# A change to a kernel

A Trainium2 kernel in Tile. Each change is traced through the code before it is run; then its result is given, and at the end why.

## The inputs

From the reference program:

~~~python
D_MODEL = 1024
BATCH = 1
SEQ = 256
DEPTH = 2
GRID_W = 64
CTX_LEN = 256
D_FF = 2816
CONV_WIDTH = 31
CONV_PAD = (CONV_WIDTH - 1) // 2
N_Q_HEADS = 16
N_KV_HEADS = 4
HEAD_DIM = 64
WINDOW = 128
BLOCK = 128
ROPE_BASE = 10000.0
NORM_EPS = 1e-6
N_MOD = 9
N_CONV_LAYERS = (DEPTH + 1) // 2
N_ATTN_LAYERS = DEPTH // 2
Q_DIM = N_Q_HEADS * HEAD_DIM
KV_DIM = N_KV_HEADS * HEAD_DIM
kernel_name = "hybrid_conv_swa_macaron_prefix_trunk"
_drawn_inputs = setup_inputs
def setup_inputs(seed: int = 0) -> dict:
    key = jax.random.key(seed)
    ks = jax.random.split(key, 32)
    f32 = jnp.float32
    def nrm(k, shape, s):
        return jax.random.normal(k, shape, f32) * s
    D, F = D_MODEL, D_FF
    NC, NA = N_CONV_LAYERS, N_ATTN_LAYERS
    return {
        "x": nrm(ks[0], (BATCH, SEQ, D), 1.0),
        "c": nrm(ks[1], (BATCH, D), 1.0),
        "ctx": nrm(ks[2], (BATCH, CTX_LEN, D), 1.0),
        "c_ctx": nrm(ks[3], (D,), 1.0),
        "norm_g": 1.0 + nrm(ks[4], (DEPTH, 3, D), 0.05),
        "ada_w": nrm(ks[5], (DEPTH, D, N_MOD * D), D ** -0.5),
        "ada_b": nrm(ks[6], (DEPTH, N_MOD * D), 0.02),
        "ffn1_wi": nrm(ks[7], (DEPTH, D, 2 * F), D ** -0.5),
        "ffn1_wo": nrm(ks[8], (DEPTH, F, D), F ** -0.5),
        "ffn2_wi": nrm(ks[9], (DEPTH, D, 2 * F), D ** -0.5),
        "ffn2_wo": nrm(ks[10], (DEPTH, F, D), F ** -0.5),
        "conv_pw1_w": nrm(ks[11], (NC, D, 2 * D), D ** -0.5),
        "conv_pw1_b": nrm(ks[12], (NC, 2 * D), 0.02),
        "conv_dw_w": nrm(ks[13], (NC, CONV_WIDTH, D), CONV_WIDTH ** -0.5),
        "conv_dw_b": nrm(ks[14], (NC, D), 0.02),
        "conv_ln_g": 1.0 + nrm(ks[15], (NC, D), 0.05),
        "conv_ln_b": nrm(ks[16], (NC, D), 0.02),
        "conv_pw2_w": nrm(ks[17], (NC, D, D), D ** -0.5),
        "conv_pw2_b": nrm(ks[18], (NC, D), 0.02),
        "attn_w_qkv": nrm(ks[19], (NA, D, Q_DIM + 2 * KV_DIM), D ** -0.5),
        "attn_w_o": nrm(ks[20], (NA, Q_DIM, D), Q_DIM ** -0.5),
        "attn_sink": nrm(ks[21], (NA, N_Q_HEADS), 1.0),
        "final_g": 1.0 + nrm(ks[22], (D,), 0.05),
    }
def setup_inputs(seed=0):
    import zlib
    import numpy as np
    out = dict(_drawn_inputs(seed))
    spreads = {}
    factors = {'conv_pw1_b': 8.0,
     'conv_dw_b': 5.915,
     'conv_ln_g': 2.692,
     'conv_ln_b': 7.995,
     'conv_pw2_b': 4.608,
     'attn_sink': 24.715}
    for name, (base, spread) in spreads.items():
        noise = np.random.default_rng([zlib.crc32(name.encode()), seed]).standard_normal(out[name].shape)
        drawn = base * np.exp(spread * noise) if base else spread * noise
        out[name] = __import__('jax').numpy.asarray(drawn.astype(out[name].dtype))
    for name, factor in factors.items():
        out[name] = (out[name] * factor).astype(out[name].dtype)
    return out
~~~

## The kernel

This version passes the check below. Parts that the changes do not touch are left out, as marked.

~~~python
from contextlib import ExitStack
from itertools import chain
import numpy as np
import concourse.bass as bass
import concourse.tile as tile
from concourse import mybir
from concourse.masks import make_identity
from concourse._compat import with_exitstack
F32 = mybir.dt.float32
F32R = mybir.dt.float32r
BF16 = mybir.dt.bfloat16
AF = mybir.ActivationFunctionType
ALU = mybir.AluOpType
P = 128
D = 1024
CT = D // P
T = 256
NFF = 22
GROUPS = ((0, 8), (8, 15), (15, 22))
CW = 31
UW = T + CW - 1
EPS = 1e-6
# ... lines 23 to 40 stand in the diff
        "x505 A4 X3 x606 N3 E5 C2 x604 D0 O0 A5 X4 x606 N4 e6 C3 L0 A6 X5 x702 N5 E6 C4 h0 x703 D1 O1 A7 X6 x702 N6 "
        "C5 L0 x703 A8 X7 x703 N7 C6 h0 x703 D2 O2 A9 X8 W00 N8 e7 C7 A10 X9 W01 N9 E7 C8 W02 D3 O3 A11 X10 W10 N10 "
        "C9 L0 W11 A12 X11 W03 N11 C10 h0 W12 D4 O4 A13 X12 W04 N12 C11 f0 W13 A14 X13 W14 N13 C12 W20 D5 O5 A15 X14 "
# ... lines 44 to 50 stand in the diff
QP = range(6)
SEQ = ("c1 g00 g10 c1 g20 c2 g01 g11 g21 c1 w12 x00 y00 w1 x01 y01 w5 x10 q0 x11 y10 w2 y11 d0 q1 a0 w1 r0 d1 b0 "
       "s00 r1 V00 s10 V10 h0 u00 R0 R1 u10 w8 n00 a1 o00 n01 s20 b1 o01 V20 h1 n02 u20 m10 a2 o02 m11 b2 h2 s01 "
       "Z01 c1 m12 a3 m20 b3 h3 s11 z11 c2 f4 m21 m22 s21 z21 a4 m30 b4 h4 m31 m32 a5 m40 b5 h5 m41 m42 a6 m50 b6 "
       "h6 L4 m51 m52 a7 m60 b7 h7 m61 m62 m70 m71 m72")
NQ = 34
# ... lines 57 to 70 stand in the diff
CTX = slice(T, 2 * T)
SL = (LAT, CTX)
O_ADAB = 0
O_NG = O_ADAB + 144
O_PW1B = O_NG + 48
O_DWW = O_PW1B + 16
O_DWB = O_DWW + CT * CW
O_LNG = O_DWB + 8
O_LNB = O_LNG + 8
O_PW2B = O_LNB + 8
O_FG = O_PW2B + 8
O_CC = O_FG + 8
O_DWBP = O_CC + 16
N_PAR = O_DWBP + len(PC) * PH
@with_exitstack
def trunk(ctx, tc, a, out):
    nc = tc.nc
    const = ctx.enter_context(tc.tile_pool(name="const", bufs=1))
    rawp = ctx.enter_context(tc.tile_pool(name="rawp", bufs=2))
    hip = ctx.enter_context(tc.tile_pool(name="hip", bufs=4))
    lop = ctx.enter_context(tc.tile_pool(name="lop", bufs=4))
    adap = ctx.enter_context(tc.tile_pool(name="adap", bufs=3))
    work = ctx.enter_context(tc.tile_pool(name="work", bufs=2))
    small = ctx.enter_context(tc.tile_pool(name="small", bufs=2))
    hp = ctx.enter_context(tc.tile_pool(name="hp", bufs=1))
    mp = ctx.enter_context(tc.tile_pool(name="mp", bufs=1))
    ps = ctx.enter_context(tc.tile_pool(name="ps", bufs=5, space=bass.MemoryType.PSUM))
    pv = ctx.enter_context(tc.tile_pool(name="pv", bufs=1, space=bass.MemoryType.PSUM))
    pn = ctx.enter_context(tc.tile_pool(name="pn", bufs=2, space=bass.MemoryType.PSUM))
    par = const.tile([P, N_PAR], F32, name="par")
# ... lines 101 to 104 left out
    srow = const.tile([P, 2, D], F32, name="srow")
    junk = const.tile([P, D], BF16, name="junk")
# ... lines 107 to 116 left out
    nc.sync.dma_start(out=par, in_=a["par"])
    make_identity(nc, ident)
    nc.vector.memset(ones, 1.0)
    nc.vector.memset(k1024, 1.0 / D)
# ... lines 121 to 123 left out
    def pcol(off, i):
        return par[:, off + i:off + i + 1]
# ... lines 126 to 130 left out
    def fetch(n):
        while len(raws) < min(n, len(stream)):
# ... lines 133 to 135 left out
            raws.append(raw)
    def load_half(q):
        i = len(got) if q == 0 else len(got) - 1
        ap, sz, eng = stream[i]
        if q == 0:
            fetch(i + 1)
            got.append((hip.tile([P, 2048], F32R, tag="hi", name="hi"), lop.tile([P, 2048], F32R, tag="lo", name="lo")))
        raw, (hi, lo) = raws[i], got[i]
        h = sz // 2
        nc.scalar.activation(out=hi[:, q * h:(q + 1) * h], in_=raw[:, q * h:(q + 1) * h], func=AF.Copy)
        m = h if eng is nc.vector else h // 2
        for z in range(q * h, (q + 1) * h, m):
            eng.tensor_tensor(out=lo[:, z:z + m], in0=raw[:, z:z + m], in1=hi.bitcast(F32)[:, z:z + m], op=ALU.subtract)
        if q:
            raws[i] = None
            fetch(i + 2)
    def load(n):
        while len(got) < min(n, len(stream)):
# ... lines 154 to 158 left out
            hi = hip.tile([P, 2048], F32R, tag="hi", name="hi")
            lo = lop.tile([P, 2048], F32R, tag="lo", name="lo")
            hf = hi.bitcast(F32)
            h = sz // (4 if i >= len(stream) - NQ else 2)
            m = h if eng is nc.vector else sz // 4
            for q in range(0, sz, h):
                w = h
                nc.scalar.activation(out=hi[:, q:q + w], in_=raw[:, q:q + w], func=AF.Copy)
                for z in range(q, q + w, m):
                    e = min(z + m, q + w)
                    eng.tensor_tensor(out=lo[:, z:e], in0=raw[:, z:e], in1=hf[:, z:e], op=ALU.subtract)
            got.append((hi, lo))
# ... lines 171 to 174 left out
        load(i + 1 + ahead)
        b = got[i]
        got[i] = None
        return b
    def add(aps, pool=()):
        for k, (ap, sz) in enumerate(aps):
            stream.append((ap, sz, nc.gpsimd if k in pool else nc.vector))
    def add_ffn(l, w, pool):
        aps = []
        for gi, (lo_, hi_) in enumerate(GROUPS):
            aps += [(a[f"wi{w}_{l}"][j], 2048) for j in range(lo_, hi_)]
            aps += [(a[f"wo{w}_{l}_{gi}"][cp], 2 * (hi_ - lo_) * P) for cp in range(4)]
        add(aps, pool)
# ... lines 188 to 194 stand in the diff
    add([(a["qkv"][i], 2048) for i in range(6)], QP)
    add([(a["wo"][i], 2048) for i in range(4)], range(3))
    add_ffn(1, 2, EDGE[2:])
    def mm3(o, wh, wl, xh, xl, first, last):
        nc.tensor.matmul(o, wh, xh, start=first, stop=False)
        nc.tensor.matmul(o, wh, xl, start=False, stop=False)
        return nc.tensor.matmul(o, wl, xh, start=False, stop=last)
    def split(src, hi, lo, hif):
        i_ = nc.scalar.activation(out=hi, in_=src, func=AF.Copy)
        return i_, nc.vector.tensor_tensor(out=lo, in0=src, in1=hif, op=ALU.subtract)
    todo = [(0, t) for t in range(16, 72)] + [(1, t) for t in range(72)]
    LATONLY = set((1, t) for t in range(40, 72))
    done = [0]
    def ada(n):
        for _ in range(n):
# ... lines 210 to 213 left out
            wt = adap.tile([P, D], F32, tag="adaw", name="adaw")
            nc.sync.dma_start(out=wt, in_=a[f"adaT{l}"][t])
            for s in range(1 if (l, t) in LATONLY else 2):
                nc.vector.tensor_tensor_reduce(
                    out=junk, in0=wt, in1=srow[:, s, :], scale=1.0, scalar=pcol(O_ADAB, 72 * l + t),
                    op0=ALU.mult, op1=ALU.add, accum_out=cols[l][:, t, s:s + 1])
# ... lines 220 to 224 left out
    def accum(s, c, tail=False):
        if c == 0:
            nc.scalar.activation(out=acc[s], in_=X[:, c, SL[s]], func=AF.Square)
        else:
            sq = work.tile([P, T], F32, tag="sq", name="sq")
# ... lines 230 to 232 left out
            nc.vector.tensor_tensor(out=acc[s], in0=acc[s], in1=sq, op=ALU.add)
    def bcast(cl, dst):
        dg = small.tile([P, 2, P], F32, tag="dg", name="dg")
        for b in range(2):
            nc.vector.tensor_scalar(out=dg[:, b], in0=ident, scalar1=cl[:, b:b + 1], scalar2=None, op0=ALU.mult)
        return nc.tensor.matmul(dst[:, 0:2 * P], ones, dg.rearrange("p b k -> p (b k)"), start=True, stop=True)
    powed = [None]
    def rstd_root(s, sq=None):
        parts = [acc[s]] if sq is None else [acc[s], sq]
# ... lines 242 to 246 left out
    def root_of(pc):
        v = small.tile([P, 2], F32, tag="v", name="v")
        nc.vector.tensor_scalar(out=v, in0=pc[:, 0:2], scalar1=EPS, scalar2=None, op0=ALU.add)
# ... lines 250 to 252 left out
    def rstd(s, sq=None, r=None):
        r = rstd_root(s, sq) if r is None else r
        R = pn.tile([P, 512], F32, tag="pn", name="pn")
        bcast(r, R)
        return R
    coef = {}
    def coefs(l, i):
        if (l, i) not in coef:
            ada_until(l, 24 * i + 16)
            A = small.tile([P, CT, 2], F32, tag="A", name="A")
            ns = 1 if (l, i) == (1, 2) else 2
            for s in range(ns):
                nc.vector.scalar_tensor_tensor(
                    out=A[:, :, s], in0=cols[l][:, 24 * i + 8:24 * i + 16, s], scalar=1.0,
                    in1=par[:, O_NG + 24 * l + 8 * i:O_NG + 24 * l + 8 * i + 8], op0=ALU.add, op1=ALU.mult)
            coef[l, i] = A
        return coef[l, i]
    def norm(s, l, i, r=None):
        coefs(l, i)
        with tc.high_priority(offset=HP):
            R = rstd(s) if r is None else r
            for c in range(CT):
                modulate(s, c, l, i, R[:, :T])
    def modulate_a(s, c, l, i, R, two=0):
# ... lines 277 to 298 left out
    XG = []
    def ffn(l, i, streams, pre_ctx, mid, per_block, begun=None, later=None):
# ... lines 301 to 316 left out
        def glu(blk, kk, sl, inter):
            hi, lo = blk
# ... lines 319 to 334 left out
        def glu_end(g, u, kk, sl):
            n = sl.stop - sl.start
            sg = work.tile([P, 512], F32, tag="sg", name="sg")
            nc.scalar.activation(out=sg[:, :n], in_=g[:, :n], func=AF.Silu)
            mt = work.tile([P, 512], F32, tag="mt", name="mt")
            nc.vector.tensor_tensor(out=mt[:, :n], in0=sg[:, :n], in1=u[:, :n], op=ALU.mult)
            order[0] = split(mt[:, :n], MH[:, kk, sl], ML[:, kk, sl], MHf[:, kk, sl])[1]
        def outp(blk, n, cp, sl, gate, last):
            nonlocal fin
            hi, lo = blk
            w_ = sl.stop - sl.start
            for cc in range(2):
                c = 2 * cp + cc
                o_ = ps.tile([P, 512], F32, tag="ps", name="o")
# ... lines 349 to 351 left out
                for s in streams:
                    if SL[s].start >= sl.start and SL[s].stop <= sl.stop:
                        order[0] = residual(s, c, o_[:, SL[s].start - sl.start:SL[s].stop - sl.start], gate[:, c, s:s + 1])
                        if last:
                            fin = accum(s, c, len(streams) == 1)
                            if len(streams) == 1:
                                if c % 4 == 0:
                                    XG.append(adap.tile([P, 4, T], F32, tag="adaw", name="XG"))
# ... lines 360 to 408 left out
    R0 = work.tile([P, 2, T], F32, tag="mt", name="R0")
    sel = const.tile([P, 2], F32, name="sel")
    A0 = small.tile([P, CT, 2], F32, tag="A", name="A")
    coef[0, 0] = A0
    b1 = const.tile([P, CT], F32, name="b1")
# ... lines 414 to 417 left out
        for _ in range(n):
            nc.tensor.matmul(gu[2][1][:, 0:P], ones, ident, start=True, stop=True)
    def load_chunk():
        j = len(chunks)
        if j in (0, 2, 6):
            big.append(mp.tile([P, 2, CT, 256], F32, tag=("mh", "ml", None, "mh")[j // 2], name="ch"))
# ... lines 424 to 444 left out
        asb = work.tile([P, 512], F32, tag="sg", name="asb")
# ... lines 446 to 464 left out
    def first_mm(c, k, z=(0, 3)):
        hi, lo = hb[k]
# ... lines 467 to 472 left out
    with tc.manual_schedule(engines=MS):
# ... lines 474 to 477 left out
        for q in (2, 3):
            nc.vector.tensor_tensor(out=sel, in0=sel, in1=ident[:, 32 * q:32 * q + 2], op=ALU.add)
# ... lines 480 to 483 left out
        xx = [(hip, lop)[s].tile([P, CT, T], F32, tag=("hi", "lo")[s], name="xx") for s in range(2)]
        rs = [const.tile([P, 2], F32, name=f"r{s}") for s in range(2)]
        def squares(v):
# ... lines 487 to 490 left out
            nc.vector.tensor_tensor(out=z[:, c + 2:c + 4], in0=xs[:, 2:], in1=xs[:, 2:], op=ALU.mult)
            nc.vector.tensor_tensor(out=z[:, c:c + 2], in0=z[:, c:c + 2], in1=z[:, c + 2:c + 4], op=ALU.add)
# ... lines 493 to 501 left out
        def root(s):
            r = rs[s]
            nc.vector.tensor_reduce(out=r, in_=pc[:, 4 * s:4 * s + 4].rearrange("p (b h) -> p b h", h=2),
                                    axis=mybir.AxisListType.X, op=ALU.add)
            nc.gpsimd.tensor_tensor(out=r, in0=r, in1=nhalf[:, 0:2], op=ALU.pow)
        dgs = []
        def diag(s):
            dgs.append(small.tile([P, 2, P], F32, tag="dg", name="dg"))
            nc.vector.tensor_tensor(out=dgs[s], in0=ident[:, None, :].to_broadcast([P, 2, P]),
                                    in1=rs[s][:, :, None].to_broadcast([P, 2, P]), op=ALU.mult)
        def spread(s):
            nc.tensor.matmul(gu[2][0][:, SL[s]], ones, dgs[s].rearrange("p b k -> p (b k)"), start=True, stop=True)
        def keep(s):
            nc.scalar.activation(out=R0[:, s], in_=gu[2][0][:, SL[s]], func=AF.Copy)
        def fetch0(v):
            i, z = v // 10, v % 10
            if z == 0:
                if i == 2:
                    raws.append([adap.tile([P, 2, 512], F32, tag="adaw", name="rawz") for _ in range(2)])
                else:
                    t = rawp.tile([P, 2048], F32, tag="raw", name="raw")
                    raws.append([by_kt(t)[:, q] for q in range(2)])
            nc.sync.dma_start(out=raws[i][z], in_=by_kt(stream[i][0])[:, z])
        def split0(k, v):
            i, z = v // 10, v % 10
            if z == 0 and k == "s":
                got.append((hip.tile([P, 2048], F32R, tag="hi", name="hi"), lop.tile([P, 2048], F32R, tag="lo", name="lo")))
                hb.append(got[i])
                used[0] += 1
            hi, lo = (by_kt(t)[:, z] for t in hb[i])
            hf = by_kt(hb[i][0].bitcast(F32))[:, z]
            raw = raws[i][z]
            if k == "s":
                nc.scalar.activation(out=hi, in_=raw, func=AF.Copy)
                return
            for q in (0, 1) if k in "zZ" else ((0,) if k in "uU" else (1,)):
                eng = nc.vector if k in "zuv" else nc.gpsimd
                eng.tensor_tensor(out=lo[:, q], in0=raw[:, q], in1=hf[:, q], op=ALU.subtract)
            if z == 1:
                got[i] = None
        ops = {"x": squares, "y": sums, "q": root, "d": diag, "r": spread, "R": keep, "s": lambda v: split0("s", v), **{k: (lambda v, k=k: split0(k, v)) for k in "zuvZUV"}, "w": warm, "a": cols_a, "b": cols_b, "h": modulate2,
               "m": lambda v: first_mm(v // 10, v % 10), "f": fetch, "g": fetch0,
               "n": lambda v: first_mm(v // 10, v % 10, (0, 2)), "o": lambda v: first_mm(v // 10, v % 10, (2, 3)), "c": lambda v: [load_chunk() for _ in range(v)],
               "L": load}
        for t in SEQ.split():
            ops[t[0]](int(t[1:]))
        pc = xx = None
        nc.sync.dma_start(out=srow[:, 0, :], in_=a["c"].broadcast_to([P, D]))
        nc.sync.dma_start(out=srow[:, 1, :], in_=a["cctx"].broadcast_to([P, D]))
        nc.sync.dma_start(out=sink, in_=a["sink"].broadcast_to([P, 16]))
        nc.scalar.activation(out=srow, in_=srow, func=AF.Silu)
        nc.vector.tensor_scalar(out=sink8, in0=sink, scalar1=8.0, scalar2=None, op0=ALU.mult)
    chunks = big = hb = None
    ffn(0, 0, (0, 1), pre_ctx=None, mid=lambda: norm(0, 0, 1), per_block=lambda: ada(2 + (done[0] < 6)), begun=gu)
    Dt = mp.tile([P, CT, 2 * T], F32, tag="mh", name="Dt")
    U = mp.tile([P, CT, max(2 * UW, 2 * PH * UQ)], F32, tag="ml", name="U")
# ... lines 558 to 565 stand in the diff
        for kt in kts:
            for blk, u, g in cs:
                hi, lo = blk
# ... lines 569 to 588 stand in the diff
                q = slice(SL[s].start - sl.start, SL[s].stop - sl.start)
                nc.vector.scalar_tensor_tensor(out=UV[:, c, s, 15:15 + T], in0=u[:, q], scalar=pcol(O_PW1B, c), in1=sg[:, q],
                                               op0=ALU.add, op1=ALU.mult)
    def wk(c, k):
        return pcol(O_DWW, c * CW + k)
    def dview(c, a_, b_):
        return Dt[:, c, a_ * T:b_ * T].rearrange("p (s t) -> p s t", t=T)
    lag = []
    def stats(c, a_, b_):
        q = slice(a_ * T, b_ * T)
        d = Dt[:, c, q]
        if c == 0:
            nc.vector.tensor_copy(out=S1, in_=d)
            nc.scalar.activation(out=accj, in_=d, func=AF.Square)
            return
        nc.vector.tensor_tensor(out=S1[:, q], in0=S1[:, q], in1=d, op=ALU.add)
        sq = work.tile([P, 512], F32, tag="sg", name="sqj")
        nc.scalar.activation(out=sq[:, q], in_=d, func=AF.Square)
        lag.append([LAG, lambda: nc.vector.tensor_tensor(out=accj[:, q], in0=accj[:, q], in1=sq[:, q], op=ALU.add)])
# ... lines 608 to 613 left out
    def taps_v(c, a_, b_, ks=0):
        At = pv.tile([P, 512], F32, tag="pv", name="A").rearrange("p (s t) -> p s t", t=T)
        def src(k, z=slice(a_, b_)):
            return UV[:, c, z, k:k + T]
        def taps(k0, k1, z=slice(a_, b_)):
            for k in range(k0, k1):
                d = At[:, z]
                if k == 0:
                    nc.vector.tensor_scalar(out=d, in0=src(k, z), scalar1=wk(c, k), scalar2=None, op0=ALU.mult)
                else:
                    nc.vector.scalar_tensor_tensor(out=d, in0=src(k, z), scalar=wk(c, k), in1=d, op0=ALU.mult, op1=ALU.add)
                yield
        if ks:
            for s in range(2):
                yield from taps(0, ks, slice(s, s + 1))
        yield from taps(ks, CW)
        d, e = dview(c, a_, b_), At[:, a_:b_]
        ended.add(c)
        if c == 0:
            nc.vector.tensor_scalar(out=d, in0=e, scalar1=pcol(O_DWB, c), scalar2=None, op0=ALU.add)
            return
        nc.vector.scalar_tensor_tensor(out=d, in0=e, scalar=pcol(O_DWB, c), in1=K0[:, a_ * T:b_ * T].rearrange("p (s t) -> p s t", t=T),
                                       op0=ALU.add, op1=ALU.subtract)
        yield
        stats(c, a_, b_)
    def taps_p(c, a_, b_):
        def some(a_, b_, k0, k1):
            n = b_ - a_
            A_ = dview(c, a_, b_)
            if k0 == 1:
                nc.scalar.activation(out=A_, in_=UV[:, c, a_:b_, 0:T], func=AF.Identity, scale=wk(c, 0), bias=pcol(O_DWB, c))
            for k in range(k0, k1, 2):
                pr = adap.tile([P, 2, 2, T], F32, tag="adaw", name="pr")
                for q in range(2):
                    nc.scalar.activation(out=pr[:, q, :n], in_=UV[:, c, a_:b_, k + q:k + q + T], func=AF.Copy, scale=wk(c, k + q))
                for q in range(2):
                    nc.gpsimd.tensor_tensor(out=A_, in0=A_, in1=pr[:, q, :n], op=ALU.add)
                yield
        if KP:
            for s in range(a_, b_):
                yield from some(s, s + 1, 1, 1 + 2 * KP)
        yield from some(a_, b_, 1 + 2 * KP, CW)
        q = slice(a_ * T, b_ * T)
        nc.gpsimd.tensor_tensor(out=Dt[:, c, q], in0=Dt[:, c, q], in1=K0[:, q], op=ALU.subtract)
    class Queue:
        def __init__(self):
            self.gens = []
        def pump(self, n):
            while n > 0 and self.gens:
                try:
                    next(self.gens[0])
                    n -= 1
                    if self is qv:
                        step()
# ... lines 668 to 719 stand in the diff
        for z, o in ((S1[:, SL[s]], 0), (acc[s], 2)):
            for b in range(2):
                nc.tensor.matmul(pc[:, o + b:o + b + 1], z[:, b * P:(b + 1) * P], k1024, start=True, stop=True)
        return pc
    def ln_root(pc):
        m = small.tile([P, 2], F32, tag="mr", name="m")
        nc.vector.tensor_copy(out=m, in_=pc[:, 0:2])
        v = small.tile([P, 2], F32, tag="v", name="v")
        nc.vector.tensor_tensor(out=v, in0=m, in1=m, op=ALU.mult)
        nc.vector.scalar_tensor_tensor(out=v, in0=pc[:, 2:4], scalar=EPS, in1=v, op0=ALU.add, op1=ALU.subtract)
        r = small.tile([P, 2], F32, tag="r", name="r")
        nc.gpsimd.tensor_tensor(out=r, in0=v, in1=nhalf[:, 0:2], op=ALU.pow)
        return m, r
    def ln_scale(s, c, R):
        t2 = work.tile([P, T], F32, tag="t2", name="t2")
        nc.vector.tensor_tensor(out=t2, in0=Dt[:, c, SL[s]], in1=R[:, T:], op=ALU.subtract)
        nc.vector.tensor_tensor(out=t2, in0=t2, in1=R[:, :T], op=ALU.mult)
        y = work.tile([P, T], F32, tag="sq", name="sq")
        nc.scalar.activation(out=y, in_=t2, func=AF.Silu, scale=pcol(O_LNG, c), bias=pcol(O_LNB, c))
        nc.scalar.activation(out=HH[:, c, SL[s]], in_=y, func=AF.Copy)
        return y
    def ln_low(s, c, y):
        nc.vector.tensor_tensor(out=HL[:, c, SL[s]], in0=y, in1=HHf[:, c, SL[s]], op=ALU.subtract)
    def ln(s):
        with tc.high_priority(offset=HP):
            m, r = ln_root(ln_stat(s))
            R = pn.tile([P, 512], F32, tag="pn", name="pn")
            bcast(m, R[:, T:])
            bcast(r, R)
            for c in range(CT):
                ln_low(s, c, ln_scale(s, c, R))
    def proj(blk, cp, s, gate, bias):
        hi, lo = blk
        for cc in range(2):
            c = 2 * cp + cc
            o_ = ps.tile([P, 512], F32, tag="ps", name="o")
            for kt in range(CT):
                o = (cc * 8 + kt) * P
                mm3(o_[:, :T], hi[:, o:o + P], lo[:, o:o + P], HH[:, kt, SL[s]], HL[:, kt, SL[s]], kt == 0, kt == 7)
            if bias is None:
                residual(s, c, o_[:, :T], gate[:, c, s:s + 1])
            else:
                y = work.tile([P, 512], F32, tag="mt", name="y")[:, :T]
                nc.scalar.activation(out=y, in_=o_[:, :T], func=AF.Identity, bias=pcol(bias, c), scale=1.0)
# ... lines 764 to 770 stand in the diff
        return [ps.tile([P, 512], F32, tag="ps", name="ug") for _ in range(2)]
    def take():
        i = used[0]
        used[0] += 1
        b = got[i]
        got[i] = None
        return b
    load(used[0] + 2)
    with tc.manual_schedule(engines=MS):
        st = {}
        both = slice(0, 2 * T)
        def put(k, *v):
            st[k] = v[0] if len(v) == 1 else v
        def begin(c, sl):
            st["g", c] = [take() if sl != CTX else st.pop(("w", c)), *new_ug()]
# ... lines 786 to 792 left out
        def ctx_(c):
            begin(c, CTX)
            pw1_mm([st["g", c]], range(8), CTX)
        def full(c):
            begin(c, both)
            pw1_mm([st["g", c]], range(8), both)
        def end(c, sl):
            _, u, g = st.pop(("g", c))
            pw1_end(u, g, c, sl)
        def spot():
            R = st["R"] = pn.tile([P, 512], F32, tag="pn", name="pn")
            bcast(st.pop("r"), R)
# ... lines 805 to 807 left out
        def shift():
            while 0 not in ended:
                qv.pump(1)
            pk = pn.tile([P, 512], F32, tag="pn", name="pn")
            nc.tensor.matmul(pk, ones, Dt[:, 0, :], start=True, stop=True)
            nc.scalar.activation(out=K0, in_=pk, func=AF.Copy, scale=1.0 / P)
        def first_stats():
            nc.vector.tensor_tensor(out=Dt[:, 0, :], in0=Dt[:, 0, :], in1=K0, op=ALU.subtract)
            stats(0, 0, 2)
        def tap(c, n):
            gen = st.setdefault(("t", c), taps_t(c))
            for _ in range(n):
                next(gen, None)
        def closed():
            qv.pump(99)
            step(9)
        def root():
            st["m"], st["r"] = ln_root(st.pop("pc"))
            st["R"] = pn.tile([P, 512], F32, tag="pn", name="pn")
        ops = {
            "A": lat, "r": lambda _: put("r", rstd_root(1)), "B": lambda _: spot(),
# ... lines 829 to 837 stand in the diff
            "o": lambda c: ln_low(0, c, st.pop(("n", c)))}
        for t in SEQ2.split():
# ... lines 840 to 846 stand in the diff
    pb = [block(ahead=3 - k) for k in range(4)]
    for cp in range(4):
        proj(pb[cp], cp, 0, g2, O_PW2B)
    norm(0, 0, 2)
    for cp in range(4):
        proj(pb[cp], cp, 1, g2, O_PW2B)
    pb = None
    left = {}
    ffn(0, 2, (0, 1), pre_ctx=lambda: norm(1, 0, 2), mid=lambda: norm(0, 1, 0),
        per_block=lambda: ada(1 + (done[0] < 56)))
    ffn(1, 0, (0, 1), pre_ctx=lambda: norm(1, 1, 0), mid=None, per_block=lambda: ada(2), later=left)
    rest = {}
    def left_mm(c):
        o_ = rest[c] = ps.tile([P, 512], F32, tag="ps", name="o")
        (hi, lo), n = left["b"][c // 2 - 2], left["n"]
        for kk in range(n):
            o = (c % 2 * n + kk) * P
            mm3(o_[:, :T], hi[:, o:o + P], lo[:, o:o + P], left["H"][:, kk, CTX], left["L"][:, kk, CTX], kk == 0, kk == n - 1)
            yield
    def left_square(c):
        residual(1, c, rest.pop(c)[:, :T], left["g"][:, c, 1:2])
        rest["sq", c] = work.tile([P, T], F32, tag="sq", name="sq")
# ... lines 869 to 878 left out
    cs = work.tile([P, 512], F32, tag="sg", name="cs")
# ... lines 880 to 884 left out
    g2 = cols[1][:, 40:48, :]
# ... lines 886 to 888 left out
    def qkv_bank(k):
        QH, QL = qk
        QHf = QH.bitcast(F32)
        if k in (1, 3):
            z = slice(0, T) if k == 1 else slice(T, 512)
# ... lines 894 to 897 left out
    def keep_room():
        left.clear()
        qk.extend(mp.tile([P, 3072], F32R, tag=g, name="Q" + g[1].upper()) for g in ("mh", "ml"))
    def qkv_mm(k):
        if k not in (3, 5):
            blk = take()
# ... lines 904 to 907 left out
        hi, lo = blk
        bank = banks[k] = (ps if k < 3 else pn).tile([P, 512], F32, tag="ps" if k < 3 else "pn", name="o")
        sl = SL[1] if k in (3, 5) else SL[0]
        for q, kt in [(q, kt) for kt in range(CT) for q in range(2)] if k == 0 else [(q, kt) for q in range(2) for kt in range(CT)]:
                d = bank[:, q * T:(q + 1) * T]
                if k == 0:
                    o = (q * 8 + kt) * P
                    mm3(d, hi[:, o:o + P], lo[:, o:o + P], HH[:, kt, sl], HL[:, kt, sl], kt + q == 0, kt + q == CT)
                elif k in (4, 5):
                    tk = slice(sl.start + q * P, sl.start + (q + 1) * P)
                    o = kt * T
                    mm3(d, HH[:, kt, tk], HL[:, kt, tk], hi[:, o:o + T], lo[:, o:o + T], kt == 0, kt == 7)
                else:
                    o = (q * 8 + kt) * P
                    mm3(d, hi[:, o:o + P], lo[:, o:o + P], HH[:, kt, sl], HL[:, kt, sl], kt == 0, kt == 7)
                yield
    banks, gens = {}, {}
    def pump(v):
# ... lines 926 to 928 left out
        for _ in range(n):
# ... lines 930 to 947 left out
    for _ in range(3):
        z = adap.tile([P, 2, 520], F32, tag="adaw", name="S")
        homes.append([z[:, h, :513] for h in range(2)])
    homes.append([work.tile([P, 528], F32, tag="mt", name="S")[:, :513] for _ in range(2)])
# ... lines 952 to 987 left out
            PT[t % 2] = (hip, lop)[t % 2].tile([P, 4, 512], F32, tag=("hi", "lo")[t % 2], name="PT")
# ... lines 989 to 998 left out
    ov = pv.tile([P, 2, T], F32, tag="pv", name="ov")
# ... lines 1000 to 1011 left out
        (hi, lo), o_ = acc_wo[3]
# ... lines 1013 to 1018 left out
        (hi, lo), o_ = acc_wo[cp]
# ... lines 1020 to 1023 left out
    def out_end(c):
        o_ = acc_wo[c // 2][1] if c % 2 == 0 else acc_wo.pop(c // 2)[1]
        residual(0, c, o_[:, c % 2 * T:(c % 2 + 1) * T], g2[:, c, 0:1])
        if c < 4:
            if c == 2:
                st["sg"] = work.tile([P, 512], F32, tag="sg", name="sq")
# ... lines 1030 to 1034 left out
    def out_sum(c):
        if c == 0:
            sqs.append(pn.tile([P, 512], F32, tag="pn", name="pn"))
        for b in range(2):
            nc.tensor.matmul(sqs[-1][:, b:b + 1], sqs[c][:, b * P:(b + 1) * P], k1024, start=c + b == 0, stop=c + b == CT)
    def out_spread():
        st["R"] = pn.tile([P, 512], F32, tag="pn", name="pn")
        bcast(st["root"], st["R"])
    def busy(n):
        for _ in range(n):
            nc.tensor.matmul(ov[:, 0, 0:P], ones, ident, start=True, stop=True)
    def take():
        i = used[0]
        used[0] += 1
        b = got[i]
        got[i] = None
        return b
    with tc.manual_schedule(engines=MS):
        st = {}
        def spot():
            st["R"] = pn.tile([P, 512], F32, tag="pn", name="pn")
# ... lines 1056 to 1070 left out
        def left_pump(v):
            c, n = v // 100, v % 100
            gen = rest.setdefault(("mm", c), left_mm(c))
            for _ in range(n):
                next(gen)
        ops = {"x": pump, "r": lambda _: st.update(r=root_of(rest.pop("pc"))), "B": lambda _: spot(), "a": mod_a,
               "b": lambda c: modulate_b(1, c, *st.pop(("a", c))), "e": turn, "E": keep_qkv, "t": lambda _: exp_table(),
               "A": scores, "X": exps, "N": shares, "C": shares_t, "D": values, "O": keep_values,
               "T": left_pump, "I": left_square, "J": left_sum, "U": lambda _: st.update(rl=rstd_root(0)), "V": lambda _: lat_spread(),
               "M": mod_lat, "K": lambda c: modulate_b(0, c, *st.pop(("l", c))),
               "W": lambda v: out_mm(v // 10, v % 10), "y": out_last, "Z": out_end, "p": out_sum,
               "Q": lambda _: st.update(root=root_of(sqs[-1])), "R": lambda _: out_spread(), "w": busy,
               "f": lambda _: fetch(len(got) + 2), "L": lambda _: load_half(0), "h": lambda _: load_half(1)}
        for t in SEQ3.split():
            ops[t[0]](int(t[1:] or 0))
        root = st["R"]
        sqs.clear()
        z = st = ov = homes = msk = cos2 = sin2 = cs = None
# ... lines 1089 to 1092 left out
    R = rstd(0, sq)
    for c, eng in FIN:
        xg = XG[c // 4][:, c % 4:c % 4 + 2]
        eng = nc.gpsimd if eng else nc.vector
        eng.tensor_tensor(out=xg, in0=xg, in1=R[:, None, :T].to_broadcast([P, 2, T]), op=ALU.mult)
        nc.sync.dma_start(out=out[:, c:c + 2], in_=xg)
def _cols(v):
    return np.asarray(v).reshape(-1, P).T
def _lhs(w, tiles):
    k = w.shape[0] // P
    w = w.reshape(k, P, -1, P)[:, :, tiles]
    return w.transpose(1, 2, 0, 3).reshape(P, -1)
def _rope_consts():
    pos = np.arange(T)
    inv = (np.float32(10000.0) ** (-np.arange(16, dtype=np.float32) / np.float32(16))).astype(np.float32)
    row = (pos // 64).astype(np.float32)
    col = (pos % 64).astype(np.float32)
    ang = np.stack([row[:, None] * inv, col[:, None] * inv], axis=1)
    cos, sin = np.cos(ang), np.sin(ang)
    C = np.zeros((64, T), np.float32)
    S = np.zeros((64, T), np.float32)
    for ax in range(2):
        for hf in range(2):
            d = ax * 32 + hf * 16
            C[d:d + 16] = cos[:, ax].T
            S[d:d + 16] = sin[:, ax].T if hf else -sin[:, ax].T
    return np.concatenate([C, C]), np.concatenate([S, S])
def _consts():
    i = np.arange(P)[:, None, None] + P * np.arange(2)[None, :, None]
    j = np.arange(512)[None, None, :]
    m = np.where((j < T) & (np.abs(i - j) > 128), np.float32(NEG), np.float32(0)).astype(np.float32)
    C, S = _rope_consts()
    return np.concatenate([m.reshape(P, 1024), C, S], axis=1).astype(np.float32)
def _arrays(i):
    i = {k: np.asarray(v) for k, v in i.items()}
    a = {}
    xx = np.concatenate([i["x"][0], i["ctx"][0]], axis=0).T
    a["x"] = xx.reshape(CT, P, 2, T).transpose(2, 1, 0, 3)
    a["c"] = i["c"].reshape(1, D)
    a["cctx"] = i["c_ctx"].reshape(1, D)
    cc = np.stack([i["c"][0], i["c_ctx"]], axis=1).reshape(CT, P, 2).transpose(1, 0, 2).reshape(P, 16)
    bp = np.tile(i["conv_dw_b"][0].reshape(CT, PH, CH)[list(PC)].reshape(-1, 1, CH), (1, PH, 1)).reshape(-1, P).T
    a["par"] = np.concatenate([
        _cols(i["ada_b"].reshape(-1)), _cols(i["norm_g"].reshape(-1)), _cols(i["conv_pw1_b"][0]),
        i["conv_dw_w"][0].reshape(CW, CT, P).transpose(2, 1, 0).reshape(P, CT * CW), _cols(i["conv_dw_b"][0]),
        _cols(i["conv_ln_g"][0]), _cols(i["conv_ln_b"][0]), _cols(i["conv_pw2_b"][0]), _cols(i["final_g"]), cc, bp], axis=1)
    a["ada0"] = i["ada_w"][0][:, :2048].reshape(CT, P, 2, CT, P).transpose(3, 1, 0, 2, 4).reshape(CT, P, CT, 256)
    for l in range(2):
        a[f"adaT{l}"] = i["ada_w"][l].T.reshape(72, P, D)
        for w in (1, 2):
            wi = i[f"ffn{w}_wi"][l].reshape(CT, P, 2, NFF, P)
            a[f"wi{w}_{l}"] = wi.transpose(3, 1, 2, 0, 4).reshape(NFF, P, 2048)
            wo = i[f"ffn{w}_wo"][l]
            for g, (j0, j1) in enumerate(GROUPS):
                a[f"wo{w}_{l}_{g}"] = np.stack([_lhs(wo[j0 * P:j1 * P], [2 * q, 2 * q + 1]) for q in range(4)])
    a["pw1"] = np.stack([_lhs(i["conv_pw1_w"][0], [c, 8 + c]) for c in range(8)])
    dwd = np.zeros((len(PC), PH, J, PH, CH, PH, CH), np.float32)
    w = i["conv_dw_w"][0].reshape(CW, CT, PH, CH)[:, list(PC)]
    ch = np.arange(CH)
# ... lines 1152 to 1165 stand in the diff
    q = wq[:, :1024].reshape(D, 16, 64)[:, heads].reshape(D, 1024)
    blocks = [_lhs(q, [2 * b, 2 * b + 1]) for b in range(4)]
    blocks[1:1] = [_lhs(wq[:, 1024:1280], [0, 1])]
    blocks[3:3] = [wq[:, 1280:].reshape(CT, P, T).transpose(1, 0, 2).reshape(P, 2048)]
    a["qkv"] = np.stack(blocks)
    wo = i["attn_w_o"][0].reshape(16, 64, D)[heads].reshape(D, D)
    a["wo"] = np.stack([_lhs(wo, [2 * q, 2 * q + 1]) for q in range(4)])
    a["sink"] = i["attn_sink"][0][heads].reshape(1, 16)
    a["cst"] = _consts()
    return {k: np.ascontiguousarray(v) for k, v in a.items()}
def _build(nc, arrays):
    aps = {k: nc.dram_tensor(f"in_{k}", v.shape, mybir.dt.from_np(v.dtype), kind="ExternalInput").ap()
           for k, v in arrays.items()}
# ... lines 1179 to 1181 left out
def kernel(**inputs):
# ... lines 1183 to 1188 left out
    o = np.asarray(r.results[0]["out_0"])
    return np.ascontiguousarray(o.transpose(2, 1, 0).reshape(1, T, D))
~~~

## The check

Each version is built for the chip and then run in the instruction-level simulator with its race detector on. The run must end, and the outputs must be finite and agree with the reference within bounds. A version can fail by a data race, a semaphore race, a deadlock, NaN or inf, wrong values, a read of memory that it has not written, or a refusal by the build. The simulator fills memory that was never written with NaN and refuses most reads of bytes that still belong to an earlier tile. Tile gives a tile its slot at its first write; tiles of one tag take their slots in the order in which the code first writes them, while other ready work may be reordered; a deadlock over slots is found when the kernel is built. The race detector takes semaphore waits and drains, with what follows from them, as order. Queue order serves between TensorE's matmuls and transposes, except in the row-tile case below; on another engine it does not order a compute instruction's write after an earlier compute instruction's read, whatever the distance. It also counts as data races, when nothing orders them, two engines on one PSUM bank and 32-partition quadrant, reads included; two matmuls from different row tiles of one tiling mode into one bank and quadrant; and two Pool instructions in which different Q7 cores both read or both write the same 16 partitions, the cores being counted from each operand's start partition. A wait on an engine's compute instruction covers its earlier compute instructions. Most reads of SBUF or PSUM bytes last written under another tensor's name are refused, padding included.

## Change 1, to the kernel above

~~~diff
--- before.py
+++ after.py
@@ -23,18 +23,14 @@
 NEG = -1.0e30
 HP = 400
 LNF = (9, 3)
-SEQ2 = ("A0 A1 A2 r A3 A4 B d0 A5 L a3 a0 A6 b3 b0 h a5 a2 a1 b5 L b2 b1 a4 a6 a7 b4 b6 A7 b7 h l1 l0 R1 v1 "
-        "v1 v1 C1 C0 L v1 m1 v1 v1 v1 R1 R1 v1 v1 m0 v1 R1 v1 v1 v1 v1 R1 v1 P2 v1 v1 v1 v1 P3 v1 v1 v1 v1 v1 "
-        "v1 v1 v1 v1 v1 R1 v1 v1 v1 v1 R1 v1 v1 h v1 v1 R1 E2 v1 v1 L v1 v1 v1 v1 v1 h v1 R1 v1 v1 L R1 v1 v1 "
-        "R1 v1 v1 v1 h v1 L K v1 R1 v1 v1 v1 v1 v1 v1 v1 v1 D v1 v1 v1 h v1 R1 v1 v1 R1 v1 v1 v1 v1 v1 v1 v1 "
-        "v1 E3 R1 v1 v1 v1 P4 L P5 v1 R1 E5 v1 S5 P6 v1 h v1 E4 P7 v1 v1 S4 T504 v1 v1 v1 L T504 T504 R1 v1 "
-        "T504 v1 E6 h v1 R1 L R1 T504 v1 v1 v1 v1 v1 v1 v1 v1 v1 v1 v1 h v1 S6 v1 T504 v1 v1 v1 v1 v1 R1 T604 "
-        "v1 R1 v1 T604 v1 L T504 v1 v1 v1 v1 v1 T604 v1 v1 v1 R1 E7 v1 T604 h L Q1 S7 h T604 T504 v1 v1 R1 "
-        "T604 v1 T604 v1 v1 z3 v1 G5 d1 F502 L h T704 v1 v1 v1 T704 T604 v1 G6 T704 v1 v1 v1 T704 v1 L T704 "
-        "v1 z3 v1 T704 v1 v1 T704 T704 v1 F602 v1 h z3 H70 F701 z3 v1 T404 R1 v1 v1 v1 v1 R1 s R1 z3 q v1 v1 "
-        "R1 v1 z3 v1 v1 L v1 z3 v1 v1 v1 h v1 R1 v1 v1 T404 H71 M v1 W T404 v1 z3 v1 T404 v1 n0 n1 v1 R1 v1 "
-        "v1 v1 o0 L n2 v1 v1 v1 o1 v1 z3 n3 v1 T404 v1 T404 o2 z3 v1 n5 o3 v1 v1 h v1 n4 z3 R1 o5 v1 T404 "
-        "T404 n6 F712 v1 v1 v1 o4 v1 n7 o6 F412 o7 v1 z3 v1 v1")
+SEQ2 = ("A0 A1 A2 r A3 A4 B d0 A5 L a3 a0 A6 b3 b0 h a5 a2 a1 b5 L b2 b1 a4 a6 a7 b4 b6 A7 b7 h l1 l0 R1 v1 v1 v1 "
+        "C1 C0 L v1 m1 v1 v1 v1 R1 R1 v1 v1 m0 v1 R1 v1 v1 v1 v1 R1 v1 P2 v1 v1 v1 v1 w w P3 h v1 v1 v1 v1 v1 v1 "
+        "v1 v1 R1 v1 v1 v1 E2 L v1 v1 v1 h v1 v1 v1 w w P4 v1 v1 v1 R1 v1 v1 v1 v1 E3 R1 v1 v1 L v1 v1 S304 v1 v1 "
+        "v1 R1 v1 v1 v1 h v1 v1 v1 R1 v1 v1 v1 K v1 T312 v1 R1 T312 w v1 v1 v1 T312 w v1 D w E4 v1 v1 R1 L v1 S404 "
+        "v1 v1 h v1 R1 v1 P5 v1 v1 R1 v1 v1 v1 G304 v1 v1 R1 F302 v1 v1 v1 T412 w v1 T412 w v1 v1 T412 w R1 v1 E5 "
+        "L S504 v1 h v1 v1 R1 P6 v1 v1 v1 G404 v1 v1 R1 F402 v1 T512 w v1 v1 T512 w v1 R1 T512 w E6 L S604 v1 v1 h "
+        "R1 P7 v1 v1 G504 R1 z3 v1 F502 T612 w R1 v1 v1 T612 w v1 v1 E7 S704 T612 d1 w R1 v1 Q1 v1 G604 F602 z3 "
+        "T712 L T712 T712 h H70 F701 z3 s q M W n0 n1 o0 n2 o1 L n3 o2 n4 o3 h n5 o4 n6 o5 n7 o6 o7 H71 F712 z9")
 SEQ3 = ("T406 U T401 T504 V I4 T503 J4 M0 M1 K0 M2 I5 T607 J5 K1 M3 K2 M4 I6 K3 T707 J6 M5 K4 M6 I7 K5 x008 J7 r M7 "
         "K6 K7 L0 x008 x104 B a0 a1 b0 a2 b1 a3 b2 x104 h0 a4 b3 a5 b4 x108 a6 b5 a7 b6 b7 e0 x208 E0 e1 L0 x208 E1 "
         "x308 h0 x308 E3 t0 A0 e2 L0 x402 A1 X0 x404 N0 E2 h0 x406 A2 X1 x404 N1 E4 C0 L0 x506 A3 X2 x505 N2 C1 h0 "
@@ -44,7 +40,6 @@
         "W21 N14 C13 W22 X15 W05 N15 C14 W23 W24 D6 O6 W15 C15 W25 W06 W16 D7 O7 L0 W26 W07 W17 W27 h0 Z0 Z1 Z2 Z3 "
         "Z4 y0 Z5 p0 p1 p2 p3 p4 Z6 L0 y1 p5 p6 Z7 p7 Q w7 R h0 w5")
 LP1 = range(8)
-LPD = range(8)
 KS, KP = 20, 5
 LAG = 3
 Q = (0, 1)
@@ -57,14 +52,14 @@
 AH = (2, 2, 2, 3)
 FIN = ((0, 0), (2, 0), (4, 0), (6, 0))
 NFF0 = 3
-PC = (5, 6, 7)
-HALF = 4
-PH = 2
+PC = (3, 4, 5, 6, 7)
+NV = 3
+PH = 4
 CH = P // PH
 TQ = T // PH
 J = (CW - 2 + PH) // PH + 1
 UQ = TQ + J - 1
-UN = {2: 16, 4: 12}[PH]
+UN = 12
 NU = PH * J // UN
 MS = {getattr(mybir.EngineType, e) for e in ("SP", "PE", "Pool", "Activation", "DVE")}
 LAT = slice(0, T)
@@ -188,7 +183,6 @@
     EDGE = (0, 1, 2, 30, 31, 32, 33)
     add_ffn(0, 1, tuple(range(4, 30, 2)) + EDGE[3:])
     add([(a["pw1"][i], 2048) for i in range(8)], LP1)
-    add([(a["dwd"][k], UN * P) for k in range(NU * len(PC) + 2)], LPD)
     add([(a["pw2"][i], 2048) for i in range(4)], range(4))
     add_ffn(0, 2, range(34))
     add_ffn(1, 1, range(34))
@@ -558,8 +552,9 @@
     UV = U[:, :, :2 * UW].rearrange("p c (s w) -> p c s w", s=2)
     UP = U[:, :, :2 * PH * UQ].rearrange("p c (h s w) -> p c h s w", h=PH, s=2)
     for z in (slice(0, 15), slice(15 + T, UW)):
-        nc.gpsimd.memset(UV[:, :HALF + 1, :, z], 0.0)
-    nc.gpsimd.memset(U[:, HALF + 1:], 0.0)
+        nc.gpsimd.memset(UV[:, :NV, :, z], 0.0)
+    for z in (slice(0, J // 2), slice(J // 2 + TQ, UQ)):
+        nc.gpsimd.memset(U[:, NV:].rearrange("p c (x w) -> p c x w", w=UQ)[:, :, :, z], 0.0)
     SK = adap.tile([P, 2, 2 * T], F32, tag="adaw", name="SK")
     S1, K0 = SK[:, 0], SK[:, 1]
     def pw1_mm(cs, kts, sl, first=True):
@@ -569,20 +564,20 @@
                 for q, dst in enumerate((u, g)):
                     o = (q * 8 + kt) * P
                     mm3(dst[:, :sl.stop - sl.start], hi[:, o:o + P], lo[:, o:o + P], HH[:, kt, sl], HL[:, kt, sl], kt == 0, kt == 7)
+    flat = {}
+    def phases(c, h0, h1):
+        for h in range(h0, h1):
+            z = flat[c][h * CH:(h + 1) * CH].rearrange("p (s t) -> p s t", t=T)
+            for q in range(PH):
+                nc.scalar.activation(out=UP[q * CH:(q + 1) * CH, c, h, :, J // 2:J // 2 + TQ], in_=z[:, :, q::PH], func=AF.Copy)
     def pw1_end(u, g, c, sl):
         n = sl.stop - sl.start
         sg = work.tile([P, 512], F32, tag="sg", name="sg")
         nc.scalar.activation(out=sg[:, :n], in_=g[:, :n], func=AF.Sigmoid, bias=pcol(O_PW1B, 8 + c), scale=1.0)
         if c in PC:
-            u2, g2 = (v.rearrange("p (s t) -> p s t", t=T) for v in (u, sg))
-            for h in range(PH):
-                r = slice(h * CH, (h + 1) * CH)
-                for q in range(PH):
-                    t0 = (q - 15) % PH
-                    i0 = (15 + t0) // PH
-                    nc.vector.scalar_tensor_tensor(
-                        out=UP[q * CH:(q + 1) * CH, c, h, :, i0:i0 + TQ], in0=u2[r, :, t0::PH],
-                        scalar=par[r, O_PW1B + c:O_PW1B + c + 1], in1=g2[r, :, t0::PH], op0=ALU.add, op1=ALU.mult)
+            z = work.tile([P, 512], F32, tag="mt", name="z")
+            nc.vector.scalar_tensor_tensor(out=z, in0=u, scalar=pcol(O_PW1B, c), in1=sg, op0=ALU.add, op1=ALU.mult)
+            flat[c] = z
             return
         for s in range(2):
             if SL[s].start >= sl.start and SL[s].stop <= sl.stop:
@@ -668,52 +663,35 @@
                 except StopIteration:
                     self.gens.pop(0)
     qv, qp = Queue(), Queue()
-    UHL = []
-    def upart(z, c):
-        if c == HALF:
-            return z[:, len(PC) * 2 * PH * UQ:][:, :UW]
-        i = PC.index(c) * 2 * PH * UQ
-        return z[:, i:i + 2 * PH * UQ].rearrange("p (h s w) -> p h s w", h=PH, s=2)
-    def split_u(c):
-        if not UHL:
-            UHL.append(hip.tile([P, 2048], F32R, tag="hi", name="UH"))
-            UHL.append(lop.tile([P, 2048], F32R, tag="lo", name="UL"))
-        split(UV[:, HALF, 1] if c == HALF else UP[:, c], upart(UHL[0], c), upart(UHL[1], c), upart(UHL[0].bitcast(F32), c))
+    dws = []
+    def dw_load():
+        k = len(dws)
+        if k == NU * len(PC):
+            return
+        z = (hip, lop)[k % 2].tile([P, UN * P], F32, tag=("hi", "lo")[k % 2], name="dw")
+        nc.sync.dma_start(out=z, in_=a["dwd"][k])
+        dws.append(z)
     def taps_t(c):
         o_ = ps.tile([P, 512], F32, tag="ps", name="o")
         gone[c] = ov = o_.rearrange("p (h s t) -> p h s t", h=PH, s=2)
-        uh, ul = (upart(z, c) for z in UHL)
-        if c == HALF:
-            for k in range(CW):
-                if k % UN == 0:
-                    hi, lo = take()
-                w = slice(k % UN * P, k % UN * P + P)
-                mm3(o_[:, :T], hi[:, w], lo[:, w], uh[:, k:k + T], ul[:, k:k + T], k == 0, k == CW - 1)
-                yield
-            return
         for v in range(PH * J):
             h, j = v // J, v % J
             if v % UN == 0:
-                hi, lo = take()
-            w = slice(v % UN * P, v % UN * P + P)
-            mm3(ov[:, h], hi[:, w], lo[:, w], uh[:, h, :, j:j + TQ], ul[:, h, :, j:j + TQ], j == 0, j == J - 1)
+                k = NU * PC.index(c) + v // UN
+                w, dws[k] = dws[k], None
+            nc.tensor.matmul(ov[:, h], w[:, v % UN * P:v % UN * P + P], UP[:, c, h, :, j:j + TQ], start=j == 0, stop=j == J - 1)
             yield
     gone = {}
-    def spread(c, half=None):
-        for s in range(2) if half is None else (half,):
-            for h in range(PH):
-                d = Dt[h * CH:(h + 1) * CH, c, s * T:(s + 1) * T].rearrange("p (t q) -> p t q", q=PH)
-                for p in range(PH):
-                    r = slice(p * CH, (p + 1) * CH)
-                    b = O_DWBP + PC.index(c) * PH + h
-                    nc.scalar.activation(out=d[:, :, p], in_=gone[c][r, h, s], func=AF.Identity, bias=par[r, b:b + 1], scale=1.0)
+    def spread(c, h0, h1, s0=0, s1=2):
+        for h in range(h0, h1):
+            d = Dt[h * CH:(h + 1) * CH, c, s0 * T:s1 * T].rearrange("p (s t q) -> p s t q", s=s1 - s0, q=PH)
+            for p in range(PH):
+                r = slice(p * CH, (p + 1) * CH)
+                b = O_DWBP + PC.index(c) * PH + h
+                nc.scalar.activation(out=d[:, :, :, p], in_=gone[c][r, h, s0:s1], func=AF.Identity, bias=par[r, b:b + 1], scale=1.0)
     def centre(c, a_, b_):
         q = slice(a_ * T, b_ * T)
-        if c == HALF:
-            nc.vector.scalar_tensor_tensor(out=Dt[:, c, q], in0=gone[c].rearrange("p h s t -> p (h s t)")[:, :T],
-                                           scalar=pcol(O_DWB, c), in1=K0[:, q], op0=ALU.add, op1=ALU.subtract)
-        else:
-            nc.vector.tensor_tensor(out=Dt[:, c, q], in0=Dt[:, c, q], in1=K0[:, q], op=ALU.subtract)
+        nc.vector.tensor_tensor(out=Dt[:, c, q], in0=Dt[:, c, q], in1=K0[:, q], op=ALU.subtract)
         stats(c, a_, b_)
     def ln_stat(s):
         pc = pn.tile([P, 512], F32, tag="pn", name="pn")
@@ -764,7 +742,7 @@
                 residual(s, c, y, gate[:, c, s:s + 1])
             fin = accum(s, c, bias is None)
         return fin
-    qv.gens += [taps_v(0, 0, 2, KS), taps_v(2, 0, 2), taps_v(3, 0, 2), taps_v(4, 0, 1)]
+    qv.gens += [taps_v(0, 0, 2, KS), taps_v(2, 0, 2)]
     qp.gens += [taps_p(1, 0, 2)]
     coefs(0, 1)
     def new_ug():
@@ -829,9 +807,9 @@
             "a": lambda c: put(("a", c), *modulate_a(1, c, 0, 1, st["R"][:, :T], 1)),
             "b": lambda c: modulate_b(1, c, *st.pop(("a", c))),
             "l": lambda c: end(c, LAT), "m": lambda c: end(c, CTX), "E": lambda c: end(c, both),
-            "C": ctx_, "P": full, "S": split_u, "v": qv.pump, "R": qp.pump, "L": lambda _: load_half(0), "h": lambda _: load_half(1),
+            "C": ctx_, "P": full, "S": lambda v: phases(v // 100, v // 10 % 10, v % 10), "w": lambda _: dw_load(), "v": qv.pump, "R": qp.pump, "L": lambda _: load_half(0), "h": lambda _: load_half(1),
             "d": lambda v: ready(AF.Silu, ones[:, 0:1]) if v else ready(AF.Sigmoid, HHf[:, CT - 1, 0:1]), "K": lambda _: shift(), "D": lambda _: first_stats(),
-            "T": lambda v: tap(v // 100, v % 100), "G": lambda c: spread(c), "H": lambda v: spread(v // 10, v % 10),
+            "T": lambda v: tap(v // 100, v % 100), "G": lambda v: spread(v // 100, v // 10 % 10, v % 10), "H": lambda v: spread(v // 10, 0, PH, v % 10, v % 10 + 1),
             "F": lambda v: centre(v // 100, v // 10 % 10, v % 10), "Q": lambda c: stats(c, 0, 2), "z": step,
             "s": lambda _: (closed(), put("pc", ln_stat(0))), "q": lambda _: root(), "M": lambda _: bcast(st["m"], st["R"][:, T:]),
             "W": lambda _: bcast(st["r"], st["R"]), "n": lambda c: put(("n", c), ln_scale(0, c, st["R"])),
@@ -840,7 +818,8 @@
             ops[t[0]](int(t[1:] or 0))
         assert not qv.gens and not qp.gens and not lag
         st = None
-    UHL.clear()
+    dws.clear()
+    flat.clear()
     ln(1)
     ada_until(0, 64)
     g2 = cols[0][:, 40:48, :]
@@ -1152,14 +1131,11 @@
     for j in range(J):
         for q in range(PH):
             for p in range(PH):
-                k = PH * j + q - p
+                k = PH * (j - J // 2) + q - p + CW // 2
                 if 0 <= k < CW:
                     dwd[:, :, j, q, ch, p, ch] = w[k]
     dwd = dwd.reshape(len(PC), NU, UN, P, P).transpose(0, 1, 3, 2, 4)
-    diag = np.zeros((2, P, 16, P), np.float32)
-    for k in range(CW):
-        diag[k // 16, np.arange(P), k % 16, np.arange(P)] = i["conv_dw_w"][0, k, HALF * P:(HALF + 1) * P]
-    a["dwd"] = np.concatenate([dwd.reshape(-1, P, UN * P), diag.reshape(-1, P, UN * P)])
+    a["dwd"] = dwd.reshape(-1, P, UN * P)
     a["pw2"] = np.stack([_lhs(i["conv_pw2_w"][0], [2 * q, 2 * q + 1]) for q in range(4)])
     heads = [4 * (2 * (t // 4) + h) + t % 4 for t in range(8) for h in range(2)]
     wq = i["attn_w_qkv"][0]
~~~

### Trace

1. Diff, in order.
   - `SEQ2` is rewritten (new `w`, `S`, `G`, `F` arguments); `LPD` goes.
   - `PC` becomes five channels, `PH` 4, `NV` 3, `UN` 12.
   - `dwd` leaves the weight stream.
   - The `U` halo memsets change.
   - `pw1_end` writes a flat `z` (tag "mt"), and `phases` copies it into `UP` on ScalarE.
   - `split_u` goes; `dw_load` DMAs F32 tap matrices into tags "hi" and "lo".
   - `taps_t` uses one F32 matmul per step (tag "ps").
   - `spread` and `centre` change form.
   - `qv.gens` shrinks to channels 0 and 2.
   - The ops table, the clears and the host `dwd` layout follow.

2. Constants. J = (31-2+4)//4+1 = 9, TQ = 64, UQ = 72, NU = 36/12 = 3, so there are 15 tap tiles. `U` rows are max(572, 576) = 576 elements, 128 bytes more per partition over 8 channels. `par` gains 14 columns. Growth is small.

3. Is the tap index right? Output time 4i+p reads phase q at index i+j, which is time 4(i+j-4)+q. The host uses `k = PH * (j - J // 2) + q - p + CW // 2`, which is that offset plus 15. At j=0, k = q-p-1; at j=8, k = 31+q-p. Taps 0 to 30 are all covered. The flatten (h, j) to 36 = 3×12 matches `v // UN`. Values agree.

4. Is every `UP` byte written before a matmul reads it? Indices 0:4 and 68:72 come from the memset with w=72 over 8 rows; 4:68 come from `phases(c, 0, 4)`. S304, S404, S504, S604 and S704 each precede the first T of their channel. Channels 0 to 2 keep the `UV` halo. This closes.

5. PSUM: `ov[:, h]` holds 128 columns, with four groups in one bank one after another. `start` at j=0 clears bits, not data, as the Trainium skill's PSUM page states, and each earlier group is finished. In written order the `ps` tag peaks at two ug pairs: 4 of 5.

6. Do "hi" and "lo" (4 slots each) hold the stream and the `dw` tiles? Call the pw1 blocks b0 to b7.
   - First `w w`: hi = b2, b3, b4, dw0.
   - After `D w`: hi = b5, b6, dw4, dw6, all live. The next `L` writes b7 on ScalarE and needs a slot, which P5 frees. P5 stands later in the text but on TensorE.
   - P5 needs b5 (ready), HH, and two `ps` banks, which are free beside P4's pair and channel 3's tap output. TensorE proceeds and the stall ends.
   - At E5 `L`, P6 frees b6 the same way; at E6 `L`, P7 frees b7. The last blocks b10 and b11 take slots of dw12 and dw14. No cycle here.

7. When does the vector queue run out? `taps_v(0, 0, 2, KS)` with KS=20 yields 2×20+11 = 51 times. `taps_v(2, 0, 2)` yields 31+1 = 32 times, then calls `stats(2, 0, 2)`. That is 83 yields, and the 84th pump runs `stats(2)` and ends the queue.

8. Counting `v1` in the new `SEQ2`:
   - 3 by the end of its first line, 25 by the second, 49 by the third.
   - Fourth line: 60 at K, 66 at D, 69 at S404.
   - Fifth line: 73 at P5, 78 at G304, 80 at F302, 83 at the first T412. The `v1` after that T412's `w` is number 84.
   
   K comes after v52, where channel 0 has ended. D precedes all later `stats`. E2 comes at v30, before channel 2's first tap at v52. These orders close.

9. Are delayed adds issued in time? `stats` writes `sq = work.tile([P, 512], F32, tag="sg", name="sqj")` on ScalarE and appends `[LAG, lambda: ...]` with LAG=3; the VectorE add that last reads `sq` is issued only by `step`. `pump` reads `while n > 0 and self.gens:` and calls `step()` only after a successful `next`. At v84 `next` raises StopIteration, so no step follows. From v85 `self.gens` is empty, and every `v1` does nothing. The body of `step` is left out, but it is not called.

10. Trace of tag "sg", pool `work` with `bufs=2`:
    - F302 allocates sq3. Steps at v81, v82 and v83 serve LAG 3, so its slot can come back.
    - v84: `stats(2)` allocates sq2, slot one, with its add pending.
    - E5: `sg`, slot two. Sigmoid writes it, the `z` product reads it, and it is released.
    - F402: `stats(4)` allocates sq4, slot two, add pending. The following `v1 T512 w v1 v1 T512 w v1` cannot step.
    - E6: `pw1_end` asks for a third `sg`, with sq2 and sq4 both unread by their adds.
    - The next step is `z3` after G504, well past E6.

11. Does another engine break the wait, as P5 did in step 6? The reads freeing sq2 and sq4 are `nc.vector.tensor_tensor(out=accj...)`, issued at `z3`, so after E6's `scalar_tensor_tensor(out=z, in0=u, ..., in1=sg` on the same VectorE queue. That instruction needs E6's Sigmoid, which needs a slot, which needs the later adds. The section runs under `tc.manual_schedule(engines=MS)`, and `MS` includes DVE and Activation, so the adds cannot be moved ahead. The cycle is closed.

12. Could the slots come free by some other path? `tap` and `dw_load` call no `step`; `closed` comes only at `s`, after E7. If `step` fired one count later than assumed, sq3 would also stay pending, which only worsens it.

13. Remaining places. R1 reaches its 21st pump after K, so K0 exists, and Q1 follows. `spread` shapes are [32, 2, 64] on both sides, or [32, 1, 64] for H70 and H71. `flat` tiles are read by their S before the next E writes "mt".

14. Forecast: the arithmetic and weight slots hold, but the "sg" slots should form a cycle at E6 on every schedule that keeps VectorE's order, to be found while building. The residual doubt is the omitted body of `step` and how the manual schedule treats slots.

Verdict before the run: it deadlocks (chance of passing: 14 in 100).

### Result

The version deadlocked.

~~~text
DeadlockException: Deadlock detected!
Tile sg_3981 (needed by I-3982, InstActivation from kernel.py::576) is waiting for a slot of tag 'sg' (without tag= or offset=, a tile's tag is its name) of pool 'work' (bufs=2); all of that tag's slots are held by sqj_3802, sqj_3931.
If the tiles on a line above must be live at the same time, raise bufs= for their tag or give some of them another tag.
  line 1163, in kernel: _build(nc, arrays)
  line 1156, in _build: with tile.TileContext(nc, schedule_with_timeline_sim=True) as tc:
~~~

## Trying a fix

Steps 9 to 11 found it. The holders `sqj_3802` and `sqj_3931` are sq2 and sq4, and `sg_3981` is E6's. A repair must issue both adds before E6; `z3` there does. E7 gets one too, since sq5 and sq1 are otherwise pending when F602 needs a slot.

~~~diff
--- before.py
+++ after.py
@@ -29,6 +29,6 @@
         "v1 R1 v1 v1 v1 h v1 v1 v1 R1 v1 v1 v1 K v1 T312 v1 R1 T312 w v1 v1 v1 T312 w v1 D w E4 v1 v1 R1 L v1 S404 "
         "v1 v1 h v1 R1 v1 P5 v1 v1 R1 v1 v1 v1 G304 v1 v1 R1 F302 v1 v1 v1 T412 w v1 T412 w v1 v1 T412 w R1 v1 E5 "
-        "L S504 v1 h v1 v1 R1 P6 v1 v1 v1 G404 v1 v1 R1 F402 v1 T512 w v1 v1 T512 w v1 R1 T512 w E6 L S604 v1 v1 h "
-        "R1 P7 v1 v1 G504 R1 z3 v1 F502 T612 w R1 v1 v1 T612 w v1 v1 E7 S704 T612 d1 w R1 v1 Q1 v1 G604 F602 z3 "
+        "L S504 v1 h v1 v1 R1 P6 v1 v1 v1 G404 v1 v1 R1 F402 v1 T512 w v1 v1 T512 w v1 R1 T512 w z3 E6 L S604 v1 v1 h "
+        "R1 P7 v1 v1 G504 R1 z3 v1 F502 T612 w R1 v1 v1 T612 w v1 v1 z3 E7 S704 T612 d1 w R1 v1 Q1 v1 G604 F602 z3 "
         "T712 L T712 T712 h H70 F701 z3 s q M W n0 n1 o0 n2 o1 L n3 o2 n4 o3 h n5 o4 n6 o5 n7 o6 o7 H71 F712 z9")
 SEQ3 = ("T406 U T401 T504 V I4 T503 J4 M0 M1 K0 M2 I5 T607 J5 K1 M3 K2 M4 I6 K3 T707 J6 M5 K4 M6 I7 K5 x008 J7 r M7 "
~~~

The VectorE adds of sq2 and sq4 now precede E6's product and need only Squares that ScalarE issued earlier, so both slots come back. After E7 only sq1 and sq6 are pending before the next `z3`. The "hi" and "lo" slots recount to four each through b11, and channel 1's 21st `R1` precedes Q1. What remains is the omitted body of `step`, likely serving LAG 3 with one `z3`, and values not yet run. Chance of passing: 77 in 100.

The patched version passed the check.

The run confirms that the patch cures the cycle, not the chip's behaviour, as the patched version was not run on one. "A repair must issue both adds before E6" is false: one freed slot serves the Sigmoid. The E7 `z3`, untested alone, is a precaution: F602's wait would end at the `z3` behind it. Sq2, sq4 and sq5 lose nothing but their places after later VectorE work.

## Why change 1 failed

A delayed reader must not stand, on its own engine's queue, behind work that waits for the slot it frees; the message and the code give this rule. Before the change the queue also held `taps_v(3, 0, 2)` and `taps_v(4, 0, 1)`, so later `v1` tokens still stepped, and the first `F` token, `F502`, stood after `E7`, so no `centre` square was pending at an `E` token.

On a chip. The build stops while the instructions are being ordered, so no program exists and nothing reaches a chip.

The trace in hindsight. Steps 7 and 9 to 11 decided it, and what they conclude holds: 83 yields, an ended queue, two squares waiting at E6.

Step 8's totals from K on are one too high. The `v1` count is 59 at K and 79 at F302, and number 84 is the first `v1` after the second T412, still before E5. So four pumps step after F302, v80 to v83, and not the three of step 10. Step 12 is therefore wrong that sq3 would stay pending if `step` fired one count later.

Steps 9 and 10 rested in part on the omitted body of `step`. The patch adds no step before E5 and passed, which bears out step 10's view that sq3 was served: with sq3 unread beside sq2, E5's `sg` would have found no slot. The failing run settles the doubt over how the manual schedule treats slots. The patched version passed, and F602's wait would end at the `z3` behind it even without the one before E7, so no second fault lay behind the first.

To carry over. When a change shortens a generator queue whose pumping also issues delayed readers, count its yields against the pump tokens. Where a tag's slots run out, check that a reader that frees one stands behind no work on its own engine that waits for that slot, directly or through another engine.
